# A change to a kernel

A Trainium2 kernel in Tile. Each change is traced through the code before it is run; then its result is given, and at the end why.

## The inputs

From the reference program:

~~~python
D_MODEL = 2048
BATCH = 1
SEQ = 256
DEPTH = 2
GRID_W = 64
N_MIXERS = 2
HEAD_DIM = 128
A_HEADS = 16
A_KV_HEADS = 4
ROPE_THETA = 10000.0
A_Q_BLOCK = 128
A_QKV_WIDTH = (A_HEADS + 2 * A_KV_HEADS) * HEAD_DIM
B_GROUPS = ((128, 1), (512, 4), (2048, 16))
B_HEADS_PER_GROUP = 8
B_Q_BLOCK = 64
B_WIDTH = len(B_GROUPS) * B_HEADS_PER_GROUP * HEAD_DIM
B_QKV_WIDTH = 3 * B_WIDTH
REL_BUCKETS = 32
REL_MAX_DISTANCE = 1024
D_FF = 5632
CONV_WIDTH = 3
EPS = 1e-6
NEG_INF = -1e30
N_A_LAYERS = (DEPTH + 1) // 2
N_B_LAYERS = DEPTH // 2
kernel_name = "hybrid_axial_gqa_dilated_convffn_encoder"
_drawn_inputs = setup_inputs
def setup_inputs(seed: int = 0) -> dict:
    key = jax.random.key(seed)
    ks = jax.random.split(key, 16)
    f32 = jnp.float32
    nrm = lambda k, shape, sc: jax.random.normal(k, shape, f32) * sc
    return {
        "x": jax.random.normal(ks[0], (BATCH, SEQ, D_MODEL), f32),
        "a_w_qkv": nrm(ks[1], (N_A_LAYERS, D_MODEL, A_QKV_WIDTH), D_MODEL ** -0.5),
        "a_w_o": nrm(ks[2], (N_A_LAYERS, A_HEADS * HEAD_DIM, D_MODEL), (A_HEADS * HEAD_DIM) ** -0.5),
        "a_q_gain": 1.0 + nrm(ks[3], (N_A_LAYERS, HEAD_DIM), 0.02),
        "a_k_gain": 1.0 + nrm(ks[4], (N_A_LAYERS, HEAD_DIM), 0.02),
        "b_w_qkv": nrm(ks[5], (N_B_LAYERS, D_MODEL, B_QKV_WIDTH), D_MODEL ** -0.5),
        "b_w_o": nrm(ks[6], (N_B_LAYERS, B_WIDTH, D_MODEL), B_WIDTH ** -0.5),
        "rel_bias": nrm(ks[7], (REL_BUCKETS, len(B_GROUPS) * B_HEADS_PER_GROUP), 0.5),
        "mix_norm": 1.0 + nrm(ks[8], (DEPTH, D_MODEL), 0.02),
        "ffn_norm": 1.0 + nrm(ks[9], (DEPTH, D_MODEL), 0.02),
        "w_up": nrm(ks[10], (DEPTH, D_MODEL, 2 * D_FF), D_MODEL ** -0.5),
        "conv_w": nrm(ks[11], (DEPTH, CONV_WIDTH, 2 * D_FF), CONV_WIDTH ** -0.5),
        "conv_b": nrm(ks[12], (DEPTH, 2 * D_FF), 0.01),
        "w_down": nrm(ks[13], (DEPTH, D_FF, D_MODEL), D_FF ** -0.5),
        "final_norm": 1.0 + nrm(ks[14], (D_MODEL,), 0.02),
    }
def setup_inputs(seed=0):
    import zlib
    import numpy as np
    out = dict(_drawn_inputs(seed))
    spreads = {}
    factors = {'a_q_gain': 8.0,
     'a_k_gain': 8.0,
     'mix_norm': 8.0,
     'conv_b': 5.507,
     'final_norm': 21.625,
     'ffn_norm': 4.929,
     'rel_bias': 3.565}
    for name, (base, spread) in spreads.items():
        noise = np.random.default_rng([zlib.crc32(name.encode()), seed]).standard_normal(out[name].shape)
        drawn = base * np.exp(spread * noise) if base else spread * noise
        out[name] = __import__('jax').numpy.asarray(drawn.astype(out[name].dtype))
    for name, factor in factors.items():
        out[name] = (out[name] * factor).astype(out[name].dtype)
    return out
~~~

## The kernel

This version passes the check below.

~~~python
from contextlib import ExitStack
import concourse.bass as bass
import concourse.tile as tile
from concourse import mybir
from concourse._compat import with_exitstack
F32 = mybir.dt.float32
F32R = mybir.dt.float32r
AF = mybir.ActivationFunctionType
ALU = mybir.AluOpType
AX = mybir.AxisListType
P = 128
D = 2048
NT = 256
NKT = D // P
EPS = 1e-6
NPAIR = 11
HALVES = ((0, 6), (6, 11))
SCALE = 128.0 ** -0.5
NRAW, NHL = 3, 3
AHEAD = 30
NWARM = 11
@with_exitstack
def tile_encoder(ctx: ExitStack, tc: tile.TileContext, x, xT, w_a, w_ao, q_gain, k_gain, w_b, w_bo,
                 rel_bias, gains, w_up, conv, w_down, final_norm, rope, ident_c, onehot, out):
    nc = tc.nc
    PS = bass.MemoryType.PSUM
    cpool = ctx.enter_context(tc.tile_pool(name="cpool", bufs=1))
    hpool = ctx.enter_context(tc.tile_pool(name="hpool", bufs=1))
    spool = ctx.enter_context(tc.tile_pool(name="spool", bufs=1))
    small = ctx.enter_context(tc.tile_pool(name="small", bufs=2))
    accp = ctx.enter_context(tc.tile_pool(name="accp", bufs=4, space=PS))
    psp = ctx.enter_context(tc.tile_pool(name="psp", bufs=4, space=PS))
    dpool = ctx.enter_context(tc.tile_pool(name="dpool", bufs=1, space=bass.MemoryType.DRAM))
    ident = cpool.tile([P, P], F32, name="ident")
    gain = cpool.tile([P, 4, NKT], F32, name="gain")
    nc.scalar.dma_start(gain, gains)
    nc.gpsimd.dma_start(ident, ident_c)
    h = hpool.tile([P, 2, D], F32, name="h")
    nhalf = cpool.tile([P, 8], F32, name="nhalf")
    nc.gpsimd.memset(nhalf, -0.5)
    uid = [0]
    def nm(s):
        uid[0] += 1
        return f"{s}_{uid[0]}"
    def ps_tile():
        return psp.tile([P, 512], F32, tag="ps", name=nm("ps"))
    turn = [0]
    def copy(o, i):
        turn[0] ^= 1
        if turn[0]:
            nc.scalar.activation(o, i, AF.Copy)
        else:
            nc.vector.tensor_copy(o, i)
    pending = []
    def start(gen):
        if next(gen, StopIteration) is not StopIteration:
            pending.append(gen)
    def step():
        while pending:
            if next(pending[0], StopIteration) is not StopIteration:
                return
            pending.pop(0)
    def drain():
        while pending:
            step()
    def feed(accs, lhs, wap, first, last, by_m=False, pieces=1):
        raw = spool.tile([P, 4, 512], F32, tag="raw", name=nm("raw"), bufs=NRAW)
        rawf, w = raw.rearrange("p a c -> p (a c)"), 2048 // pieces
        for i in range(pieces):
            nc.sync.dma_start(rawf[:, i * w:(i + 1) * w], wap[:, i * w:(i + 1) * w])
        def mms(order):
            for m, kt in order:
                (wh, wl), j = hls[kt // 2], kt % 2
                xh, xl = lhs[kt]
                st, sp = first and kt == 0, last and kt == 3
                c = slice(m * P, (m + 1) * P)
                nc.tensor.matmul(accs[m], xh[:, c], wh[:, j, :], start=st, stop=False)
                nc.tensor.matmul(accs[m], xh[:, c], wl[:, j, :], start=False, stop=False)
                nc.tensor.matmul(accs[m], xl[:, c], wh[:, j, :], start=False, stop=sp)
        hls = []
        for s in range(2):
            wh = spool.tile([P, 2, 512], F32R, tag="wh", name=nm("wh"), bufs=NHL)
            wl = spool.tile([P, 2, 512], F32R, tag="wl", name=nm("wl"), bufs=NHL)
            r = raw[:, 2 * s:2 * s + 2, :]
            with tc.high_priority(offset=AHEAD):
                nc.scalar.activation(wh, r, AF.Copy)
                nc.vector.tensor_tensor(wl, r, wh.bitcast(F32), ALU.subtract)
            hls.append((wh, wl))
            if not by_m:
                mms([(m, kt) for kt in (2 * s, 2 * s + 1) for m in range(2)])
                step()
        if by_m:
            mms([(m, kt) for m in range(2) for kt in range(4)])
    def new_acc():
        return [accp.tile([P, 512], F32, tag="acc", name=nm("acc")) for _ in range(2)]
    def project(w, n, lhs, kgs, by_m=False):
        accs = new_acc()
        for i, kg in enumerate(kgs):
            end = i == len(kgs) - 1
            feed(accs, [lhs[4 * kg + j] for j in range(4)], w[n, kg], i == 0, end, by_m and end)
        return accs
    def project2(w, n0, n1, lhs, kgs, late, first_done, hook=None):
        a0, a1 = new_acc(), new_acc()
        early = len(kgs) - late
        for k, part in enumerate((range(early), range(early, len(kgs)))):
            if k == 1:
                drain()
            for accs, n in ((a0, n0), (a1, n1)):
                for i in part:
                    kg = kgs[i]
                    if hook is not None:
                        hook(n == n0, kg)
                    feed(accs, [lhs[4 * kg + j] for j in range(4)], w[n, kg], i == 0, i == len(kgs) - 1,
                         pieces=2 if hook is not None and i == 0 and n == n0 else 1)
                if k == 1 and n == n0:
                    first_done(a0)
        return a1
    def split(hi, lo, src):
        if lo is None:
            copy(hi, src)
            return
        nc.scalar.activation(hi, src, AF.Copy)
        nc.vector.tensor_tensor(lo, src, hi.bitcast(F32), ALU.subtract)
    def split_scaled(hi, lo, src, sc):
        nc.scalar.activation(hi, src, AF.Copy, scale=sc)
        if lo is None:
            return
        nc.vector.scalar_tensor_tensor(lo, src, sc, hi.bitcast(F32), ALU.mult, ALU.subtract)
    def mm3(o, lhsT, rhs, ls, rs, start, stop):
        (lh, ll), (rh, rl) = lhsT, rhs
        if ll is None:
            nc.tensor.matmul(o, lh[ls], rh[rs], start=start, stop=stop)
            return
        nc.tensor.matmul(o, lh[ls], rh[rs], start=start, stop=False)
        nc.tensor.matmul(o, lh[ls], rl[rs], start=False, stop=False)
        nc.tensor.matmul(o, ll[ls], rh[rs], start=False, stop=stop)
    def pair_tile(pool, shape, tag, bufs=1, whole=False):
        if whole:
            return pool.tile(shape, F32, tag=tag + "h", name=nm(tag), bufs=bufs), None
        return tuple(pool.tile(shape, F32R, tag=tag + c, name=nm(tag + c), bufs=bufs) for c in "hl")
    def new_slot(kt):
        return (hpool.tile([P, NT], F32R, tag=f"ah{kt}", name=nm("ah")),
                hpool.tile([P, NT], F32R, tag=f"al{kt}", name=nm("al")))
    def new_slots(kts):
        return {kt: new_slot(kt) for kt in kts}
    def sumsq_cols(ss, n, junk):
        for m in range(2):
            nc.scalar.activation(junk(), h[:, m, n * 512:(n + 1) * 512], AF.Square,
                                 accum_out=ss[:, m, n:n + 1])
    def transpose_cols(hT, n, g):
        for kp in range(2):
            if kp:
                yield
            t = ps_tile()
            for j in range(2):
                kt = 4 * n + 2 * kp + j
                for m in range(2):
                    nc.tensor.transpose(t[:, j * NT + m * P:j * NT + (m + 1) * P],
                                        h[:, m, kt * P:(kt + 1) * P], ident)
            for j in range(2):
                kt = 4 * n + 2 * kp + j
                hi = hpool.tile([P, NT], F32R, tag=f"xh{kt}", name=nm("xh"))
                lo = hpool.tile([P, NT], F32R, tag=f"xl{kt}", name=nm("xl"))
                split_scaled(hi, lo, t[:, j * NT:(j + 1) * NT], gain[:, g, kt:kt + 1])
                hT[kt] = (hi, lo)
    def late_transpose(hT, n, g):
        for _ in range(2):
            yield
        yield from transpose_cols(hT, n, g)
    def rsqrt_mean(dst, ss, n):
        w = ss.shape[-1]
        ms = small.tile([P, w], F32, tag="ms", name=nm("ms"))
        nc.vector.tensor_scalar(ms, ss, 1.0 / n, EPS, op0=ALU.mult, op1=ALU.add)
        nc.gpsimd.tensor_tensor(dst, ms, nhalf[:, :w], ALU.pow)
    warm = spool.tile([P, 2, 512], F32R, tag="wl", name="warm", bufs=NHL)
    nc.vector.memset(warm[:, 0, :].bitcast(F32), 0.0)
    wps = ps_tile()
    for _ in range(NWARM):
        nc.tensor.matmul(wps, warm[:, 0, :P], warm[:, 0, :], start=True, stop=True)
    def finish_rstd(ss):
        tot = small.tile([P, 2], F32, tag="tot", name=nm("tot"))
        nc.vector.tensor_reduce(tot, ss, axis=AX.X, op=ALU.add)
        rstd = small.tile([P, 2], F32, tag="rstd", name=nm("rstd"))
        rsqrt_mean(rstd, tot, D)
        return rstd
    def add_residual(accs, n):
        for m in range(2):
            hs = h[:, m, n * 512:(n + 1) * 512]
            nc.vector.tensor_tensor(hs, accs[m], hs, ALU.add)
    def new_ss():
        return small.tile([P, 2, 4], F32, tag="ss", name=nm("ss"))
    def junk_of(pool):
        return lambda: pool.tile([P, 512], F32, tag="junk", name=nm("junk"))
    def ffn(l, hT, ss_in, g_next, last, side=None):
        with tc.tile_pool(name=nm("fpool"), bufs=1) as fp:
            junk = junk_of(fp)
            cw = fp.tile([P, 4, 2 * NPAIR * 4], F32, name=nm("cw"))
            nc.gpsimd.dma_start(cw, conv[l])
            rstd = finish_rstd(ss_in)
            part = small.tile([P, 2], F32, tag="part", name=nm("part"), bufs=1)
            hTn, ss = {}, new_ss()
            if last:
                fin = fp.tile([P, D], F32, name="fin")
                nc.gpsimd.dma_start(fin, final_norm.partition_broadcast(P))
            def up_post(accs, blk, cv, after=None):
                us = []
                for m in range(2):
                    u = fp.tile([P, 512], F32, tag="us", name=nm("us"), bufs=4)
                    nc.scalar.activation(u, accs[m], AF.Copy, scale=rstd[:, m:m + 1])
                    us.append(u)
                yield
                for cp in range(2):
                    yield
                    t = ps_tile()
                    for j in range(2):
                        c = 2 * cp + j
                        for m in range(2):
                            nc.tensor.transpose(t[:, j * NT + m * P:j * NT + (m + 1) * P],
                                                us[m][:, c * P:(c + 1) * P], ident)
                    for j in range(2):
                        c = 2 * cp + j
                        ct = blk * 4 + c
                        s = t[:, j * NT:(j + 1) * NT]
                        o = cv[:, c, :]
                        nc.scalar.activation(o, s, AF.Identity, bias=cw[:, 3, ct:ct + 1],
                                             scale=cw[:, 1, ct:ct + 1])
                        for d0, d1, s0, tap in ((P, NT, 0, 0), (1, P, P, 0), (0, P, P, 2), (P, NT - 1, 1, 2)):
                            nc.vector.scalar_tensor_tensor(o[:, d0:d1], s[:, s0:s0 + d1 - d0],
                                                           cw[:, tap, ct:ct + 1], o[:, d0:d1],
                                                           ALU.mult, ALU.add)
                if after is not None:
                    yield
                    after()
            def glu(cg, cv, slots, k0):
                nc.scalar.activation(cg, cg, AF.Silu)
                nc.vector.tensor_tensor(cg, cg, cv, ALU.mult)
                for c in range(4):
                    hi, lo = slots[k0 + c]
                    split(hi, lo, cg[:, c, :])
            kgs = list(range(4))
            for hf, (p0, p1) in enumerate(HALVES):
                slots = {}
                for p in range(p0, p1):
                    slots.update(new_slots(range(4 * (p - p0), 4 * (p - p0) + 4)))
                    cg, cv = (fp.tile([P, 4, NT], F32, tag=t, name=nm(t), bufs=2) for t in ("cg", "cv"))
                    def after(cg=cg, cv=cv, slots=slots, k0=4 * (p - p0)):
                        glu(cg, cv, slots, k0)
                    if p == 0:
                        va = project2(w_up[l], p, NPAIR + p, hT, kgs, 1,
                                      lambda a, p=p, cg=cg: start(up_post(a, p, cg)))
                    else:
                        start(up_post(project(w_up[l], p, hT, kgs), p, cg))
                        va = project(w_up[l], NPAIR + p, hT, kgs)
                    start(up_post(va, NPAIR + p, cv, after))
                    if p == 1 and side is not None:
                        side()
                def done(accs, n):
                    if hf == 1 and last:
                        for m in range(2):
                            cols = slice(n * 512, (n + 1) * 512)
                            hs = h[:, m, cols]
                            nc.vector.tensor_tensor(hs, accs[m], hs, ALU.add)
                            if n < 3:
                                nc.scalar.activation(junk(), hs, AF.Square, accum_out=ss[:, m, n:n + 1])
                                nc.gpsimd.tensor_tensor(hs, hs, fin[:, cols], ALU.mult)
                            else:
                                nc.vector.scalar_tensor_tensor(junk(), hs, 1.0, hs, ALU.mult, ALU.mult,
                                                               accum_out=ss[:, m, n:n + 1])
                                finish(m)
                        if n == 2:
                            nc.vector.tensor_reduce(part, ss[:, :, :3], axis=AX.X, op=ALU.add)
                            nc.vector.tensor_scalar(part, part, 1.0 / D, EPS, op0=ALU.mult, op1=ALU.add)
                        return
                    add_residual(accs, n)
                    if hf == 1:
                        sumsq_cols(ss, n, junk)
                        start(late_transpose(hTn, n, g_next))
                def finish(m):
                    ms = small.tile([P, 1], F32, tag="ms", name=nm("ms"))
                    nc.vector.tensor_scalar(ms, ss[:, m, 3:4], 1.0 / D, part[:, m:m + 1],
                                            op0=ALU.mult, op1=ALU.add)
                    r = small.tile([P, 1], F32, tag="rstd", name=nm("rstd"))
                    nc.gpsimd.tensor_tensor(r, ms, nhalf[:, :1], ALU.pow)
                    for n in (3, 0, 1, 2):
                        hs = h[:, m, n * 512:(n + 1) * 512]
                        if n == 3:
                            nc.vector.scalar_tensor_tensor(hs, hs, r, fin[:, n * 512:(n + 1) * 512],
                                                           ALU.mult, ALU.mult)
                        elif n == 0 or m == 0:
                            nc.scalar.activation(hs, hs, AF.Copy, scale=r)
                        else:
                            nc.vector.tensor_scalar(hs, hs, r, None, op0=ALU.mult)
                        eng = nc.scalar if m == 1 and n % 2 == 0 else nc.sync
                        eng.dma_start(out.rearrange("(p m) c -> m p c", m=2)[m, :, n * 512:(n + 1) * 512], hs)
                np_ = p1 - p0
                wd = w_down[l][:, p0:p1]
                done(project2(wd, 0, 1, slots, list(range(np_)), 1, lambda a: done(a, 0)), 1)
                for n in (2, 3):
                    done(project(wd, n, slots, list(range(np_)), last and hf == 1 and n == 3), n)
        return hTn, ss
    def out_proj(w, slots, kgs, late, g_next, junk):
        hTn, ss = {}, new_ss()
        def done(accs, n):
            add_residual(accs, n)
            sumsq_cols(ss, n, junk)
            start(late_transpose(hTn, n, g_next))
        done(project2(w, 0, 1, slots, kgs, late, lambda a: done(a, 0)), 1)
        for n in (2, 3):
            done(project(w, n, slots, kgs), n)
        return hTn, ss
    def evac_scaled(pool, accs, rstd, bufs=2):
        o = pool.tile([P, 2, 512], F32, tag="stg", name=nm("stg"), bufs=bufs)
        for m in range(2):
            nc.scalar.activation(o[:, m, :], accs[m], AF.Copy, scale=rstd[:, m:m + 1])
        return o
    def evac_split(pool, accs, rstd, whole=False):
        hi, lo = pair_tile(pool, [P, 2, 512], "v", 1, whole)
        for m in range(2):
            split_scaled(hi[:, m, :], lo if lo is None else lo[:, m, :], accs[m], rstd[:, m:m + 1])
        return hi, lo
    def heads_T(o, s):
        for hp in range(2):
            if hp:
                yield
            t = ps_tile()
            for j in range(2):
                for m in range(2):
                    i = 2 * hp + j
                    nc.tensor.transpose(t[:, j * NT + m * P:j * NT + (m + 1) * P],
                                        s[:, m, i * P:(i + 1) * P], ident)
            hi, lo = (v if v is None else v[:, 2 * hp:2 * hp + 2, :].rearrange("p a c -> p (a c)") for v in o)
            split(hi, lo, t)
    def mixer_a():
        with tc.tile_pool(name="apool", bufs=1) as ap:
            junk = junk_of(ap)
            hT, ss_in = {}, new_ss()
            kgs = list(range(4))
            rp = ap.tile([P, 2, 2, P], F32, name="rp")
            gbs = [ap.tile([P, P], F32, name=f"gb{i}") for i in range(2)]
            tabs = {}
            rstd = []
            def tables():
                nc.sync.dma_start(rp, rope)
                for (nme, g), gb in zip((("k", k_gain), ("q", q_gain)), gbs):
                    nc.sync.dma_start(gb, g.partition_broadcast(P))
                    ct = ap.tile([P, 2, P], F32, name="ct_" + nme)
                    st = ap.tile([P, 2, P], F32, name="st_" + nme)
                    gv = gb.rearrange("p (f e c) -> p f e c", f=2, e=2)
                    for m in range(2):
                        nc.gpsimd.tensor_tensor(ct[:, m, :], rp[:, 0, m, :], gb, ALU.mult)
                        so = st[:, m, :].rearrange("p (f e c) -> p f e c", f=2, e=2)
                        si = rp[:, 1, m, :].rearrange("p (f e c) -> p f e c", f=2, e=2)
                        for e in range(2):
                            nc.gpsimd.tensor_tensor(so[:, :, e, :], si[:, :, e, :], gv[:, :, 1 - e, :], ALU.mult)
                    tabs[nme] = (ct, st)
            def load_xT(n):
                xt = ap.tile([P, 4, NT], F32, tag=("qTh", "qTl", "vh", "vl")[n], name=nm("xt"))
                nc.sync.dma_start(xt, xT[:, 4 * n:4 * n + 4, :])
                for j in range(4):
                    kt = 4 * n + j
                    hT[kt] = (hpool.tile([P, NT], F32R, tag=f"xh{kt}", name=nm("xh")),
                              hpool.tile([P, NT], F32R, tag=f"xl{kt}", name=nm("xl")))
                    split_scaled(*hT[kt], xt[:, j, :], gain[:, 0, kt:kt + 1])
            def load_x(n):
                nc.sync.dma_start(h[:, :, n * 512:(n + 1) * 512],
                                  x[:, n * 512:(n + 1) * 512].rearrange("(p m) c -> p m c", m=2))
                sumsq_cols(ss_in, n, junk)
            def hook(first_block, kg):
                if first_block and kg < 3:
                    load_xT(kg)
                elif first_block:
                    load_x(2)
                    load_x(3)
                    rstd.append(finish_rstd(ss_in))
                elif kg == 0:
                    load_xT(3)
                elif kg == 1:
                    load_x(0)
                    tables()
                elif kg == 2:
                    load_x(1)
            def qk_post(accs, which):
                s = evac_scaled(ap, accs, rstd[0], 1)
                ct, st = tabs[which]
                ssq = small.tile([P, 8], F32, tag="ssq", name=nm("ssq"))
                r = small.tile([P, 8], F32, tag="rqk", name=nm("rqk"), bufs=3)
                ro = ap.tile([P, 2, 512], F32, tag="ro", name=nm("ro"))
                t2 = ap.tile([P, 2, 512], F32, tag="t2", name=nm("t2"))
                sq = ap.tile([P, 2, 512], F32, tag="sq", name=nm("sq"))
                for m in range(2):
                    nc.scalar.activation(sq[:, m, :], accs[m], AF.Square, scale=rstd[0][:, m:m + 1])
                rv, sv = (t.rearrange("p m (a c) -> p m a c", a=4) for t in (ro, s))
                nc.vector.tensor_tensor(rv, sv, ct[:, :, None, :].to_broadcast([P, 2, 4, P]), ALU.mult)
                for m in range(2):
                    t5, s5 = (t[:, m, :].rearrange("p (a f e c) -> p a f e c", a=4, f=2, e=2) for t in (t2, s))
                    st5 = st[:, m, :].rearrange("p (f e c) -> p f e c", f=2, e=2)
                    for e in range(2):
                        nc.gpsimd.tensor_tensor(t5[:, :, :, e, :], s5[:, :, :, 1 - e, :],
                                                st5[:, None, :, e, :].to_broadcast([P, 4, 2, 32]), ALU.mult)
                nc.vector.tensor_tensor(ro, ro, t2, ALU.add)
                nc.vector.tensor_reduce(ssq, sq.rearrange("p m (a c) -> p (m a) c", a=4), axis=AX.X, op=ALU.add)
                rsqrt_mean(r, ssq, P)
                return ro, r
            slots = new_slots(range(16))
            kT = pair_tile(ap, [P, 4, NT], "kT")
            def k_gen(accs):
                ro, rk = qk_post(accs, "k")
                for m in range(2):
                    kv = ro[:, m, :].rearrange("p (a c) -> p a c", a=4)
                    nc.vector.tensor_tensor(kv, kv, rk[:, 4 * m:4 * m + 4, None].to_broadcast([P, 4, P]),
                                            ALU.mult)
                yield
                yield
                yield from heads_T(kT, ro)
            va = project2(w_a, 4, 5, hT, kgs, 1, lambda a: start(k_gen(a)), hook)
            v = evac_split(ap, va, rstd[0])
            def attend(g, accs):
                ro, rq = qk_post(accs, "q")
                nc.vector.tensor_scalar(rq, rq, SCALE, None, op0=ALU.mult)
                rqv = rq.rearrange("p (m a) -> p m a", m=2)
                qT = pair_tile(ap, [P, 4, NT], "qT")
                yield
                yield
                yield
                for _ in heads_T(qT, ro):
                    pass
                prs, pTs, ots = {}, {}, {}
                for k in range(6):
                    yield
                    if k < 4:
                        i = k
                        s = ps_tile()
                        for m in range(2):
                            mm3(s[:, m * NT:(m + 1) * NT], qT, kT,
                                (slice(None), i, slice(m * P, (m + 1) * P)), (slice(None), g), True, True)
                        mx = small.tile([P, 2], F32, tag="mx", name=nm("mx"), bufs=3)
                        nc.vector.tensor_reduce(mx, s.rearrange("p (m c) -> p m c", m=2), axis=AX.X,
                                                op=ALU.max, negate=True)
                        nc.vector.tensor_tensor(mx, mx, rqv[:, :, i], ALU.mult)
                        pr = ap.tile([P, 2, NT], F32, tag="pr", name=nm("pr"), bufs=2)
                        l = small.tile([P, 2], F32, tag="l", name=nm("l"), bufs=3)
                        for m in range(2):
                            nc.scalar.activation(pr[:, m, :], s[:, m * NT:(m + 1) * NT], AF.Exp,
                                                 bias=mx[:, m:m + 1], scale=rq[:, 4 * m + i:4 * m + i + 1],
                                                 accum_out=l[:, m:m + 1])
                        nc.vector.reciprocal(l, l)
                        for m in range(2):
                            nc.vector.tensor_scalar(pr[:, m, :], pr[:, m, :], l[:, m:m + 1], None, op0=ALU.mult)
                        prs[i] = pr
                    if 1 <= k < 5:
                        i = k - 1
                        pr = prs.pop(i)
                        t = ps_tile()
                        for m in range(2):
                            for kt in range(2):
                                nc.tensor.transpose(t[:, kt * NT + m * P:kt * NT + (m + 1) * P],
                                                    pr[:, m, kt * P:(kt + 1) * P], ident)
                        pTs[i] = pair_tile(ap, [P, 2 * NT], "pT", 2)
                        split(pTs[i][0], pTs[i][1], t)
                    if k >= 2:
                        i = k - 2
                        pT = pTs.pop(i)
                        if i % 2 == 0:
                            ot = ps_tile()
                        j = i % 2
                        for kt in range(2):
                            mm3(ot[:, j * NT:(j + 1) * NT], v, pT,
                                (slice(None), kt, slice(g * P, (g + 1) * P)),
                                (slice(None), slice(kt * NT, (kt + 1) * NT)), kt == 0, kt == 1)
                        hi, lo = slots[4 * g + i]
                        split(hi, lo, ot[:, j * NT:(j + 1) * NT])
            for g in range(4):
                start(attend(g, project(w_a, g, hT, kgs)))
            return out_proj(w_ao, slots, kgs, 1, 1, junk)
    scr0 = dpool.tile([8, P, 512], F32, name="scr0")
    scr1 = dpool.tile([16, P, 256], F32, name="scr1")
    def bias_lines():
        with tc.tile_pool(name="lpool", bufs=1) as lp:
            oh = lp.tile([P, 1024], F32, name="oh")
            nc.gpsimd.dma_start(oh, onehot)
            rb = lp.tile([P, 24], F32, name="rb")
            nc.gpsimd.memset(rb, 0.0)
            nc.gpsimd.memset(rb[32:33, :], -1e30)
            nc.gpsimd.dma_start(rb[:32, :], rel_bias)
            lh = lp.tile([P, 24, 32], F32, name="lh")
            nc.vector.tensor_copy(lh, rb[:, :, None].to_broadcast([P, 24, 32]))
            for b in range(6):
                c0, w = ((0, 512), (512, 256), (768, 256))[b // 2]
                t = ps_tile()
                nc.tensor.matmul(t[:, :w], lh[:, 4 * b:4 * b + 4, :].rearrange("p a r -> p (a r)"),
                                 oh[:, c0:c0 + w], start=True, stop=True)
                ln = lp.tile([P, 512], F32, tag="ln", name=nm("ln"), bufs=2)
                nc.vector.tensor_copy(ln[:, :w], t[:, :w])
                dst = scr0[4 * b:4 * b + 4] if b < 2 else scr1[4 * (b - 2):4 * (b - 2) + 4]
                for i in range(4):
                    nc.gpsimd.dma_start(dst[:, 32 * i:32 * i + 32, :], ln[:, :w])
    def mixer_b(hT, ss_in):
        with tc.tile_pool(name="bpool", bufs=1) as bp:
            junk = junk_of(bp)
            rstd = finish_rstd(ss_in)
            slots = {}
            kgs = list(range(4))
            bt0 = bp.tile([P, 4, 2, NT], F32, name="bt0")
            btg = [bp.tile([P, 4, P], F32, name=f"btg{g}") for g in range(2)]
            def biases(hf, g):
                if g == 0:
                    for m in range(2):
                        for b in range(2):
                            rho, sig = divmod(255 + b - m, 2)
                            src = bass.AP(tensor=scr0.tensor,
                                          offset=scr0.offset + 4 * hf * P * 512 + sig * 256 + rho,
                                          ap=[[511, P], [P * 512, 4], [1, P]])
                            nc.gpsimd.dma_start(bt0[:, :, m, b * P:(b + 1) * P], src)
                    return [bt0[:, i] for i in range(4)]
                bt = btg[g - 1]
                src = bass.AP(tensor=scr1.tensor,
                              offset=scr1.offset + ((g - 1) * 8 + 4 * hf) * P * 256 + 127,
                              ap=[[255, P], [P * 256, 4], [1, P]])
                nc.gpsimd.dma_start(bt, src)
                return [bt[:, i] for i in range(4)]
            allp = slice(None)
            for hf in range(2):
                nmx = small.tile([P, 3, 8], F32, tag="nmx", name=nm("nmx"))
                lsum = small.tile([P, 3, 8], F32, tag="lsum", name=nm("lsum"))
                nmv = nmx.rearrange("p g (m a) -> p g m a", m=2)
                probs = []
                e = small.tile([P, 3, 8], F32, tag="e", name=nm("e"))
                def k_gen(accs, kT):
                    ks = evac_scaled(bp, accs, rstd)
                    yield
                    yield
                    yield from heads_T(kT, ks)
                def s_gen(g, accs, kT, bts, nmx=nmx, lsum=lsum, nmv=nmv, probs=probs, e=e):
                    qs = evac_scaled(bp, accs, rstd)
                    qT = pair_tile(bp, [P, 4, NT], "qT", 1, g > 0)
                    yield
                    yield
                    yield from heads_T(qT, qs)
                    W = NT if g == 0 else P
                    for i in range(4):
                        yield
                        s = ps_tile()
                        for m in range(2):
                            ks_ = (allp, i) if g == 0 else (allp, i, slice(m * P, (m + 1) * P))
                            mm3(s[:, m * W:(m + 1) * W], qT, kT, (allp, i, slice(m * P, (m + 1) * P)), ks_,
                                True, True)
                        lg = bp.tile([P, 2, NT], F32, tag="lg", name=nm("lg"), bufs=2)
                        lgv = lg[:, :, :W]
                        b = bts[i] if g == 0 else bts[i][:, None, :].to_broadcast([P, 2, P])
                        nc.vector.scalar_tensor_tensor(lgv, s[:, :2 * W].rearrange("p (m c) -> p m c", m=2),
                                                       SCALE, b, ALU.mult, ALU.add)
                        nc.vector.tensor_reduce(nmv[:, g, :, i], lgv, axis=AX.X, op=ALU.max, negate=True)
                        sl = (2 * g + 1) * 4 + i
                        if g == 0:
                            pr = [hpool.tile([P, NT], F32, tag=f"a{c}{sl}", name=nm("pr")) for c in "hl"]
                        else:
                            pt = hpool.tile([P, NT], F32, tag=f"ah{sl}", name=nm("pr"))
                            pr = [pt[:, :P], pt[:, P:]]
                        for m in range(2):
                            c = 4 * m + i
                            nc.scalar.activation(pr[m], lg[:, m, :W], AF.Exp, bias=nmx[:, g, c:c + 1],
                                                 accum_out=lsum[:, g, c:c + 1])
                        probs.append(pr)
                    if g < 2:
                        return
                    mn = small.tile([P, 8], F32, tag="mn", name=nm("mn"))
                    nc.vector.tensor_tensor(mn, nmx[:, 0, :], nmx[:, 1, :], ALU.min)
                    nc.vector.tensor_tensor(mn, mn, nmx[:, 2, :], ALU.min)
                    nc.vector.tensor_tensor(e, mn[:, None, :].to_broadcast([P, 3, 8]), nmx, ALU.subtract)
                    nc.scalar.activation(e, e, AF.Exp)
                    nc.vector.tensor_tensor(lsum, lsum, e, ALU.mult)
                    nc.vector.tensor_tensor(mn, lsum[:, 0, :], lsum[:, 1, :], ALU.add)
                    nc.vector.tensor_tensor(mn, mn, lsum[:, 2, :], ALU.add)
                    nc.vector.reciprocal(mn, mn)
                    nc.vector.tensor_tensor(e, e, mn[:, None, :].to_broadcast([P, 3, 8]), ALU.mult)
                def v_gen(g, accs, hf=hf, probs=probs, e=e):
                    v = evac_split(bp, accs, rstd, g > 0)
                    pTs = {}
                    yield
                    for k in range(5):
                        yield
                        if k < 4:
                            i = k
                            pr = probs[4 * g + i]
                            t = ps_tile()
                            for m in range(2):
                                c = 4 * m + i
                                nc.vector.tensor_scalar(pr[m], pr[m], e[:, g, c:c + 1], None, op0=ALU.mult)
                                for kt in range(2 if g == 0 else 1):
                                    nc.tensor.transpose(t[:, kt * NT + m * P:kt * NT + (m + 1) * P],
                                                        pr[m][:, kt * P:(kt + 1) * P], ident)
                            pT = pTs[i] = pair_tile(bp, [P, 2 * NT], "pT", 2, g > 0)
                            n = 2 * NT if g == 0 else NT
                            split(pT[0][:, :n], pT[1] if pT[1] is None else pT[1][:, :n], t[:, :n])
                        if k >= 1:
                            i = k - 1
                            j = i % 2
                            pT = pTs.pop(i)
                            if j == 0:
                                o = ps_tile()
                            for kt in range(2):
                                vs = (allp, kt, slice(i * P, (i + 1) * P))
                                if g == 0:
                                    mm3(o[:, j * NT:(j + 1) * NT], v, pT, vs,
                                        (allp, slice(kt * NT, (kt + 1) * NT)), kt == 0, kt == 1)
                                else:
                                    mm3(o[:, j * NT + kt * P:j * NT + (kt + 1) * P], v, pT, vs,
                                        (allp, slice(kt * P, (kt + 1) * P)), True, True)
                            sl = (2 * g + hf) * 4 + i
                            slots[sl] = new_slot(sl)
                            hi, lo = slots[sl]
                            split(hi, lo, o[:, j * NT:(j + 1) * NT])
                for g in range(3):
                    bts = biases(hf, g)
                    ka = project(w_b, 6 * g + 2 + hf, hT, kgs)
                    kT = pair_tile(bp, [P, 4, NT], "kT", 1, g > 0)
                    start(k_gen(ka, kT))
                    start(s_gen(g, project(w_b, 6 * g + hf, hT, kgs), kT, bts))
                for g in range(3):
                    start(v_gen(g, project(w_b, 6 * g + 4 + hf, hT, kgs)))
            return out_proj(w_bo, slots, [0, 2, 4, 1, 3, 5], 3, 3, junk)
    hT, ss = mixer_a()
    hT, ss = ffn(0, hT, ss, 2, False, bias_lines)
    hT, ss = mixer_b(hT, ss)
    ffn(1, hT, ss, None, True)
def _bucket(rel):
    import numpy as np
    nb, exact = 16, 8
    n = np.abs(rel)
    nf = np.maximum(n, 1).astype(np.float32)
    big = exact + (np.log(nf / np.float32(exact)) / np.float32(np.log(1024 / exact))
                   * np.float32(nb - exact)).astype(np.int32)
    big = np.minimum(big, nb - 1)
    return np.where(rel > 0, nb, 0) + np.where(n < exact, n, big)
def _constants():
    import numpy as np
    t = np.arange(NT)
    inv = (np.float32(10000.0) ** (-np.arange(32, dtype=np.float32) / np.float32(32))).astype(np.float32)
    rope = np.zeros((P, 2, 2, P), np.float32)
    for half, pos in ((0, t // 64), (1, t % 64)):
        ang = pos.astype(np.float32)[:, None] * inv[None, :]
        c, s = np.cos(ang), np.sin(ang)
        b = 64 * half
        for tab, q1, q2 in ((0, c, c), (1, -s, s)):
            rope[:, tab, :, b:b + 64] = np.concatenate([q1, q2], axis=1).reshape(P, 2, 64)
    oh = np.zeros((P, 1024), np.float32)
    pos = np.arange(512)
    rel = pos - 255
    row = np.where(np.abs(rel) <= 64, _bucket(rel), 32)
    oh[row, (pos % 2) * 256 + pos // 2] = 1.0
    pos = np.arange(255)
    rel = 2 * (pos - 127)
    for c, dil in ((512, 4), (768, 16)):
        oh[np.where(rel % dil == 0, _bucket(rel), 32), c + pos] = 1.0
    return rope, np.eye(P, dtype=np.float32), oh
def _pack(w):
    k, n = w.shape
    return w.reshape(k // 512, 4, P, n // 512, 512).transpose(3, 0, 2, 1, 4).reshape(n // 512, k // 512, P, 2048)
def kernel(**inputs):
    import numpy as np
    import concourse.bacc as _bacc
    import concourse.tile as _tile
    from concourse.bass_utils import run_bass_kernel_spmd as _run
    a = {k: np.asarray(v) for k, v in inputs.items()}
    rope, eye, oh = _constants()
    mn, fn = a["mix_norm"], a["ffn_norm"]
    gains = np.stack([mn[0], fn[0], mn[1], fn[1]]).reshape(4, NKT, P).transpose(2, 0, 1)
    conv = np.concatenate([a["conv_w"], a["conv_b"][:, None, :]], axis=1)
    conv = conv.reshape(2, 4, 88, P).transpose(0, 3, 1, 2)
    ins = [
        ("x", a["x"].reshape(NT, D)),
        ("xT", a["x"].reshape(P, 2, NKT, P).transpose(3, 2, 1, 0).reshape(P, NKT, NT)),
        ("w_a", _pack(a["a_w_qkv"][0])),
        ("w_ao", _pack(a["a_w_o"][0])),
        ("q_gain", a["a_q_gain"][0]),
        ("k_gain", a["a_k_gain"][0]),
        ("w_b", _pack(a["b_w_qkv"][0])),
        ("w_bo", _pack(a["b_w_o"][0])),
        ("rel_bias", a["rel_bias"]),
        ("gains", gains),
        ("w_up", np.stack([_pack(a["w_up"][l]) for l in range(2)])),
        ("conv", conv),
        ("w_down", np.stack([_pack(a["w_down"][l]) for l in range(2)])),
        ("final_norm", a["final_norm"]),
        ("rope", rope),
        ("ident", eye),
        ("onehot", oh),
    ]
    nc = _bacc.Bacc("TRN2", target_bir_lowering=False, num_devices=1)
    arrays, args = {}, []
    for name, v in ins:
        v = np.ascontiguousarray(v)
        arrays[f"in_{name}_dram"] = v
        args.append(nc.dram_tensor(f"in_{name}_dram", v.shape, mybir.dt.from_np(v.dtype), kind="ExternalInput").ap())
    args.append(nc.dram_tensor("out_0_dram", (NT, D), F32, kind="ExternalOutput").ap())
    with _tile.TileContext(nc) as tc:
        tile_encoder(tc, *args)
    r = _run(nc, [arrays], core_ids=[0])
    return r.results[0]["out_0_dram"].reshape(1, NT, D)
~~~

## The check

Each version is built for the chip and then run in the instruction-level simulator with its race detector on. The run must end, and the outputs must be finite and agree with the reference within bounds. A version can fail by a data race, a semaphore race, a deadlock, NaN or inf, wrong values, a read of memory that it has not written, or a refusal by the build. The simulator fills memory that was never written with NaN and refuses most reads of bytes that still belong to an earlier tile. Tile gives a tile its slot at its first write; tiles of one tag take their slots in the order in which the code first writes them, while other ready work may be reordered; a deadlock over slots is found when the kernel is built.

## Change 1, to the kernel above

~~~diff
--- before.py
+++ after.py
@@ -194,66 +194,85 @@
     def ffn(l, hT, ss_in, g_next, last, side=None):
         with tc.tile_pool(name=nm("fpool"), bufs=1) as fp:
             junk = junk_of(fp)
-            cw = fp.tile([P, 4, 2 * NPAIR * 4], F32, name=nm("cw"))
-            nc.gpsimd.dma_start(cw, conv[l])
+            shifted = fp.tile([P, 2, 512], F32, name=nm("shifted"))
+            nc.gpsimd.memset(shifted, 0.0)
             rstd = finish_rstd(ss_in)
             part = small.tile([P, 2], F32, tag="part", name=nm("part"), bufs=1)
             hTn, ss = {}, new_ss()
             if last:
                 fin = fp.tile([P, D], F32, name="fin")
                 nc.gpsimd.dma_start(fin, final_norm.partition_broadcast(P))
-            def up_post(accs, blk, cv, after=None):
-                us = []
+            blocks = [b for p in range(NPAIR) for b in (p, NPAIR + p)]
+            rows, taps = [], []
+            def load_row():
+                if blocks:
+                    rows.append(fp.tile([1, 4 * 512], F32, tag="row", name=nm("row")))
+                    nc.gpsimd.dma_start(rows[0], conv[l, blocks.pop(0)])
+            def load_taps():
+                if rows:
+                    taps.append(fp.tile([P, 4, 512], F32, tag="taps", name=nm("taps")))
+                    nc.gpsimd.partition_broadcast(taps[0].rearrange("p a c -> p (a c)"), rows.pop())
+                    load_row()
+            load_row()
+            load_taps()
+            def up_post(accs, cg=None, after=None):
+                u = fp.tile([P, 2, 512], F32, tag="u", name=nm("u"), bufs=2)
                 for m in range(2):
-                    u = fp.tile([P, 512], F32, tag="us", name=nm("us"), bufs=4)
-                    nc.scalar.activation(u, accs[m], AF.Copy, scale=rstd[:, m:m + 1])
-                    us.append(u)
+                    nc.scalar.activation(u[:, m, :], accs[m], AF.Copy, scale=rstd[:, m:m + 1])
+                yield
+                nc.sync.dma_start(shifted[1:P, 0, :], u[0:P - 1, 1, :])
+                nc.sync.dma_start(shifted[0:P - 1, 1, :], u[1:P, 0, :])
+                w = taps.pop()
+                cv = cg if cg is not None else fp.tile([P, 2, 512], F32, tag="cv", name=nm("cv"))
+                b = fp.tile([P, 2, 512], F32, tag="b", name=nm("b"))
+                c = fp.tile([P, 2, 512], F32, tag="c", name=nm("c"))
+                nc.gpsimd.tensor_tensor(b, u, w[:, 0:2, :], ALU.mult)
+                nc.gpsimd.tensor_tensor(b, b, w[:, 3:4, :].to_broadcast([P, 2, 512]), ALU.add)
+                nc.vector.tensor_tensor(cv, u, w[:, 2:3, :].to_broadcast([P, 2, 512]), ALU.mult)
+                yield
+                yield
+                nc.vector.tensor_tensor(c, shifted, w[:, 0:2, :], ALU.mult)
+                load_taps()
+                nc.vector.tensor_tensor(cv, cv, c, ALU.add)
+                yield
+                for m in range(2):
+                    nc.vector.tensor_tensor(cv[:, m, :], cv[:, m, :], b[:, 1 - m, :], ALU.add)
+                if cg is not None:
+                    nc.scalar.activation(cv, cv, AF.Silu)
+                if after is not None:
+                    yield from after(cv)
+            def glu(cg, cv, slots, k0):
+                yield
+                nc.vector.tensor_tensor(cg, cg, cv, ALU.mult)
                 yield
                 for cp in range(2):
                     yield
                     t = ps_tile()
                     for j in range(2):
-                        c = 2 * cp + j
                         for m in range(2):
+                            c = 2 * cp + j
                             nc.tensor.transpose(t[:, j * NT + m * P:j * NT + (m + 1) * P],
-                                                us[m][:, c * P:(c + 1) * P], ident)
+                                                cg[:, m, c * P:(c + 1) * P], ident)
                     for j in range(2):
-                        c = 2 * cp + j
-                        ct = blk * 4 + c
-                        s = t[:, j * NT:(j + 1) * NT]
-                        o = cv[:, c, :]
-                        nc.scalar.activation(o, s, AF.Identity, bias=cw[:, 3, ct:ct + 1],
-                                             scale=cw[:, 1, ct:ct + 1])
-                        for d0, d1, s0, tap in ((P, NT, 0, 0), (1, P, P, 0), (0, P, P, 2), (P, NT - 1, 1, 2)):
-                            nc.vector.scalar_tensor_tensor(o[:, d0:d1], s[:, s0:s0 + d1 - d0],
-                                                           cw[:, tap, ct:ct + 1], o[:, d0:d1],
-                                                           ALU.mult, ALU.add)
-                if after is not None:
-                    yield
-                    after()
-            def glu(cg, cv, slots, k0):
-                nc.scalar.activation(cg, cg, AF.Silu)
-                nc.vector.tensor_tensor(cg, cg, cv, ALU.mult)
-                for c in range(4):
-                    hi, lo = slots[k0 + c]
-                    split(hi, lo, cg[:, c, :])
+                        split(*slots[k0 + 2 * cp + j], t[:, j * NT:(j + 1) * NT])
             kgs = list(range(4))
             for hf, (p0, p1) in enumerate(HALVES):
                 slots = {}
                 for p in range(p0, p1):
                     slots.update(new_slots(range(4 * (p - p0), 4 * (p - p0) + 4)))
-                    cg, cv = (fp.tile([P, 4, NT], F32, tag=t, name=nm(t), bufs=2) for t in ("cg", "cv"))
-                    def after(cg=cg, cv=cv, slots=slots, k0=4 * (p - p0)):
-                        glu(cg, cv, slots, k0)
+                    cg = fp.tile([P, 2, 512], F32, tag="cg", name=nm("cg"), bufs=2)
+                    def after(cv, cg=cg, slots=slots, k0=4 * (p - p0)):
+                        return glu(cg, cv, slots, k0)
                     if p == 0:
                         va = project2(w_up[l], p, NPAIR + p, hT, kgs, 1,
-                                      lambda a, p=p, cg=cg: start(up_post(a, p, cg)))
+                                      lambda a, cg=cg: start(up_post(a, cg)))
                     else:
-                        start(up_post(project(w_up[l], p, hT, kgs), p, cg))
+                        ga = project(w_up[l], p, hT, kgs)
+                        start(up_post(ga, cg))
                         va = project(w_up[l], NPAIR + p, hT, kgs)
-                    start(up_post(va, NPAIR + p, cv, after))
+                    start(up_post(va, None, after))
                     if p == 1 and side is not None:
-                        side()
+                        start(side())
                 def done(accs, n):
                     if hf == 1 and last:
                         for m in range(2):
@@ -485,6 +504,8 @@
             lh = lp.tile([P, 24, 32], F32, name="lh")
             nc.vector.tensor_copy(lh, rb[:, :, None].to_broadcast([P, 24, 32]))
             for b in range(6):
+                for _ in range(4):
+                    yield
                 c0, w = ((0, 512), (512, 256), (768, 256))[b // 2]
                 t = ps_tile()
                 nc.tensor.matmul(t[:, :w], lh[:, 4 * b:4 * b + 4, :].rearrange("p a r -> p (a r)"),
@@ -666,7 +687,7 @@
     mn, fn = a["mix_norm"], a["ffn_norm"]
     gains = np.stack([mn[0], fn[0], mn[1], fn[1]]).reshape(4, NKT, P).transpose(2, 0, 1)
     conv = np.concatenate([a["conv_w"], a["conv_b"][:, None, :]], axis=1)
-    conv = conv.reshape(2, 4, 88, P).transpose(0, 3, 1, 2)
+    conv = conv[:, [0, 2, 1, 3]].reshape(2, 4, 2 * NPAIR, 512).transpose(0, 2, 1, 3).reshape(2, 2 * NPAIR, 1, 2048)
     ins = [
         ("x", a["x"].reshape(NT, D)),
         ("xT", a["x"].reshape(P, 2, NKT, P).transpose(3, 2, 1, 0).reshape(P, NKT, NT)),
~~~

### Trace

1. The diff, hunk by hunk.
- `ffn` setup: `cw` goes. `shifted` [P,2,512] arrives with a Pool memset, as do `row` [1,2048], `taps` [P,4,512], `load_row` and `load_taps`.
- `up_post`: convolves in token layout (`u`, `cv`, `b`, `c`), with two SBUF-to-SBUF DMAs on sync.
- `glu`: becomes a generator that transposes the product through `ps` tiles into slots.
- Pair loop: `cg` is [P,2,512]; block numbers are dropped; `start(side())` replaces `side()`.
- `bias_lines`: four yields before each of six blocks.
- Host: `conv` is packed as (2,22,1,2048), rows reordered [0,2,1,3].

2. Token layout. `x` is viewed as `"(p m) c -> p m c"`, so token 2p+m sits at (p,m). The token before (p,0) is (p-1,1), and `shifted[1:P, 0, :]` takes `u[0:P-1, 1, :]`. The token after (p,1) is (p+1,0), and `shifted[0:P-1, 1, :]` takes `u[1:P, 0, :]`. Host order gives w0=tap0, w1=tap2, w2=centre, w3=bias. `c = shifted*w[0:2]` is previous×tap0 at m=0 and next×tap2 at m=1. `b` is u0×tap0 and u1×tap2 plus bias, and `cv[m] += b[1-m]` crosses them: (p,0) gets u1×tap2, (p,1) gets u0×tap0. Bias lands once in each. These are the terms of the four removed slices.

3. Are the two edge rows written? `shifted[0,0]` and `shifted[127,1]` are never DMA destinations. `nc.gpsimd.memset(shifted, 0.0)` covers the whole tile before any DMA, and nothing else overwrites the edges. They remain zero, which is the padding.

4. Reuse of the single `shifted`: the next block's DMA must follow this block's `c` read. Both name the tile, so Tile records WAR and RAW, DMA completion included. The Trainium skill's DMA page warns that queue placement does not order dependent DMAs, but here the consumer is an engine op with a tracked semaphore. No operation bypasses the tile, so no race appears.

5. The tap lists. `load_row()` puts block 0 in `rows`; `load_taps()` appends to `taps`, evaluates `rows.pop()`, then loads block 11. `rows[0]` is always the new row because the list was emptied first. In `up_post`, `taps.pop()` comes in the second segment and `load_taps()` two segments later. Could another generator pop between? `step` advances only `pending[0]` until it ends, and `start` runs only the first segment, which touches just `u`. Thus pops go g0,v0,g1,v1..., matching `blocks` = 0,11,1,12,...,10,21. The 21st generator loads the 22nd taps; the last finds `rows` empty and skips. The `row` and `taps` tags have one slot, but each replacement comes after all the readers in code.

6. Host packing: (2,4,11264) to (2,4,22,512), transposed to (2,22,4,512), then rows of 2048. `conv[l, blk]` is [1,2048], matching the row. `taps[0]` flattened is [128,2048].

7. Slot contents: `cg[:, m, c*P:(c+1)*P]` is transposed into column `m*P`, and `split(*slots[k0 + 2*cp + j], ...)` uses chunk c. The down projection slices `m*P`. They agree.

8. Does the delayed `side` leave slots unwritten when the down projection reads them? A gate generator needs 4 nexts, a value generator 8, and a finishing next also advances the successor. Each project supplies 8 steps.
- p=0 ends with g0 at its third yield. p=1 finishes g0, v0 and g1; pending is [v1, side].
- p=2: v1 ends on gate step 8 and side moves to yield 2; the value steps take it to 10.
- p=3: gate to 18; value reaches 24 at step 6, ends at 7, and g2 runs two nexts.
- p=4: v2 and g3 end; v3 has done five.
- p=5: v3, g4, v4 (value step 5) and g5 end; v5 starts.
The early part of `project2` reads kg 0..4, all written by then; v5 ends on step 8 of it, ahead of `drain()` and kg 5. In half two, pairs clear every 16 steps and only kg 4 waits for the drain.

9. Backlog against slots: during side, `u` of g2, v2, g3 and v3 are all started, with `bufs=2`. Does u(g3) deadlock? It waits for g2's `u` readers, later in code: shifted DMAs, `b`, `cv`. Those need cg(p2), `b` after v1, `shifted` after v1 and already loaded taps. None needs u(g3), nor an accumulator that u(g3) frees. u(v3) waits for v2's readers, which need g2's `load_taps`; again nothing later. Tile may reorder that ready work, so the delay is no cycle. `cg` of p3 needs p1's transposes, earlier in code. `ps` tiles are written as they are made.

10. Space, in bytes. hpool: 16384+32768+49152=98304. cpool: 800. spool: 49152. small: about 1280. Sum 149536. fpool in layer 0: shifted 4096, row 8192, taps 8192, u 8192, cv 4096, b 4096, c 4096, cg 8192, junk 2048 = 51200. lpool, now held longer: 4096+96+3072+4096=11360. Total 212096, against about 208 KiB (about 212,800), so about 700 to spare. apool is 62464 against 62560 here, so the peak rises only 96 bytes. Layer 1 adds `fin` instead: 59392. It fits if nothing unprinted takes the rest. No new fpool tag is first made while lpool is open: v0 has already used them all.

11. Operand legality: every Pool operand (`u`, `b`, `w`) is SBUF; PSUM `accs` are read by ScalarE. Vector pairs start at partition 0. Only DMAs use partition 1 offsets. `partition_broadcast` on Pool from one partition: the signature and defaults are not printed, and the Trainium skill does not say; no verdict rests on it.

12. `bias_lines` still writes `scr0` and `scr1` before `mixer_b` reads them in code, since side ends at p=3.

13. Weighing: taps, layout, yield counts and slot order all hold. The riskiest access is the early down-projection read of pair 4 after the side delay, closed by v4 ending at value step 5 of p=5. What remains is the margin of about 700 bytes and the unseen broadcast builder. The forecast is a pass.

Verdict before the run: it passes the check (chance of passing: 77 in 100).

### Result

The version passed the check.

## Why change 1 passed

A near version deadlocked:

~~~text
DeadlockException: Deadlock detected!
Tile taps_808_3897 (needed by I-3898, InstPartitionBroadcast from kernel.py::214) is waiting for a slot of tag 'taps' of pool 'fpool_518' (bufs=1); all of that tag's slots are held by taps_685_3260.
Tile row_809_3899 (needed by I-3900, InstDMACopy from kernel.py::210) is waiting for a slot of tag 'row' of pool 'fpool_518' (bufs=1); all of that tag's slots are held by row_686_3262.
Tile u_793_3862 (needed by I-3863, InstActivation from kernel.py::221) is waiting for a slot of tag 'u' of pool 'fpool_518' (bufs=2); all of that tag's slots are held by u_728_3529, u_764_3697.
[cut]
~~~

From that version to this one:

~~~diff
--- before.py
+++ after.py
@@ -220,7 +220,7 @@
                 for m in range(2):
                     nc.scalar.activation(u[:, m, :], accs[m], AF.Copy, scale=rstd[:, m:m + 1])
+                yield
                 nc.sync.dma_start(shifted[1:P, 0, :], u[0:P - 1, 1, :])
                 nc.sync.dma_start(shifted[0:P - 1, 1, :], u[1:P, 0, :])
-                yield
                 w = taps.pop()
                 cv = cg if cg is not None else fp.tile([P, 2, 512], F32, tag="cv", name=nm("cv"))
~~~

The weak place is the single `shifted` tile together with two `u` slots, while `side` delays the queue. The `yield` before `nc.sync.dma_start(shifted[1:P, 0, :], u[0:P - 1, 1, :])` keeps `start` to writing `u`. The two DMAs, the `taps.pop()`, the read by `c` and `load_taps()` then come only as `pending[0]` advances, so no later block's DMA comes before an earlier block's `c` in code.

The near version put the DMAs before the `yield`, so `start` issued them at once. Counting names, `u_728`, `u_764` and `u_793` are likely v2, g3 and v3; `taps_685` is g2's and `taps_808` v2's. g2's `c` then reads `shifted` after v3's DMA from `u_793`. `u_793` waits for a slot held by `u_728` and `u_764`; v2's `b` and `cv` must read `u_728` with `taps_808`; and `taps_808` waits for `taps_685`, which g2's `c` still has to read. That closes the cycle.

The rule comes from the code's trace order and the message: the dependency follows the last write in code order, and a slot stays held until its readers are done. The build found the cycle, so no program reached a chip.

The trace in hindsight. The forecast was right. Step 9 decided it, resting on step 5's "runs only the first segment, which touches just `u`": no reader of an older block needs a later `u`.

Step 9 is false in "during side, `u` of g2, v2, g3 and v3 are all started". Side ends at step 7 of p=3's value project, and v3 starts after step 8, so only g2, v2 and g3 start during side. Its conclusion stands.

Step 8's yield counts and step 10's 212096 bytes recount correctly. Step 10's "v0 has already used them all" is false for `junk`: in layer 0 it is first made in the second half's `done`, after lpool has closed, so no new tag appears while lpool is open all the same. Step 11 left the Pool broadcast open; the pass settles that the build accepts it, and that the space fits. Step 13 ranked the down-projection read above the `shifted` order, where the near version broke.

To carry over. When generators queued in order share one tile, as `shifted` here, and an older one may still have to read it, check that everything from the tile's write to its last read comes after the first `yield`. A write issued at `start` can come ahead of an older block's read; that block then reads the wrong rows, or, with few slots upstream, the write closes a cycle.
